# A change to a kernel

A Trainium2 kernel in raw Bass. Each change is traced through the code before it is run; then its result is given, and at the end why.

## The inputs

From the reference program:

~~~python
D_MODEL = 1024
BATCH = 1
SEQ = 256
DEPTH = 2
EPS = 1e-6
HEAD_DIM = 64
ROPE_THETA = 10000.0
BLOCK = 128
SWA_HEADS = 8
SWA_KV_HEADS = 2
SWA_WINDOW = BLOCK
DSA_HEADS = 8
DSA_KV_HEADS = 2
IDX_HEADS = 4
IDX_DIM = 64
DSA_TOPK = 256
RET_HEADS = 4
RET_KEY_DIM = 64
RET_VAL_DIM = 128
RET_CHUNK = 128
POOL_WINDOWS = (2, 4, 8, 16)
POOL_GROUP_DIM = 128
N_BRANCH = 4
BRANCH_WIDTH = 512
MEM_LEN = 256
X_HEADS = 4
X_HEAD_DIM = D_MODEL // X_HEADS
D_FF = (7 * D_MODEL) // 2
N_EXPERTS = 8
TOP_K = 2
IN_SIZES = (
    SWA_HEADS * HEAD_DIM, SWA_KV_HEADS * HEAD_DIM, SWA_KV_HEADS * HEAD_DIM,
    DSA_HEADS * HEAD_DIM, DSA_KV_HEADS * HEAD_DIM, DSA_KV_HEADS * HEAD_DIM,
    IDX_HEADS * IDX_DIM, IDX_DIM, IDX_HEADS,
    RET_HEADS * RET_KEY_DIM, RET_HEADS * RET_KEY_DIM, RET_HEADS * RET_VAL_DIM, RET_HEADS * RET_VAL_DIM,
    len(POOL_WINDOWS) * POOL_GROUP_DIM,
    N_BRANCH * D_MODEL,
)
D_IN = sum(IN_SIZES)
kernel_name = "hybrid_gated_parallel_mixer_block"
def setup_inputs(seed: int = 0) -> dict:
    key = jax.random.key(seed)
    ks = jax.random.split(key, 24)
    f32 = jnp.float32
    n_dense = (DEPTH + 1) // 2
    n_moe = DEPTH // 2
    n_pool = len(POOL_WINDOWS)
    xw = X_HEADS * X_HEAD_DIM
    def dense(k, shape, fan_in):
        return jax.random.normal(k, shape, f32) * (fan_in ** -0.5)
    def gain(k, shape, scale=0.02):
        return 1.0 + scale * jax.random.normal(k, shape, f32)
    return {
        "x": jax.random.normal(ks[0], (BATCH, SEQ, D_MODEL), f32),
        "mem": jax.random.normal(ks[1], (BATCH, MEM_LEN, D_MODEL), f32),
        "positions": jnp.arange(SEQ, dtype=jnp.int32)[None, :]
        + jax.random.randint(ks[2], (BATCH, 1), 0, 1024, dtype=jnp.int32),
        "norm_mix": gain(ks[3], (DEPTH, D_MODEL)),
        "w_in": dense(ks[4], (DEPTH, D_MODEL, D_IN), D_MODEL),
        "attn_sink": 0.5 * jax.random.normal(ks[5], (DEPTH, SWA_HEADS), f32),
        "w_branch": dense(ks[6], (DEPTH, N_BRANCH, BRANCH_WIDTH, D_MODEL), BRANCH_WIDTH),
        "w_out": dense(ks[7], (DEPTH, D_MODEL, D_MODEL), D_MODEL),
        "pool_w": dense(ks[8], (DEPTH, n_pool, POOL_GROUP_DIM, POOL_GROUP_DIM), POOL_GROUP_DIM),
        "pool_scale": gain(ks[9], (DEPTH, n_pool * POOL_GROUP_DIM), 0.1),
        "norm_cross": gain(ks[10], (DEPTH, D_MODEL)),
        "norm_mem": gain(ks[11], (DEPTH, D_MODEL)),
        "w_xq": dense(ks[12], (DEPTH, D_MODEL, xw), D_MODEL),
        "w_xkv": dense(ks[13], (DEPTH, D_MODEL, 2 * xw), D_MODEL),
        "w_xo": dense(ks[14], (DEPTH, xw, D_MODEL), xw),
        "norm_ffn": gain(ks[15], (DEPTH, D_MODEL)),
        "dense_w_gu": dense(ks[16], (n_dense, D_MODEL, 2 * D_FF), D_MODEL),
        "dense_w_down": dense(ks[17], (n_dense, D_FF, D_MODEL), D_FF),
        "router_w": dense(ks[18], (n_moe, D_MODEL, N_EXPERTS), D_MODEL),
        "moe_w_gu": dense(ks[19], (n_moe, N_EXPERTS, D_MODEL, 2 * D_FF), D_MODEL),
        "moe_w_down": dense(ks[20], (n_moe, N_EXPERTS, D_FF, D_MODEL), D_FF),
        "norm_final": gain(ks[21], (D_MODEL,)),
    }
def setup_inputs(seed=0):
    import zlib
    import numpy as np
    out = dict(_drawn_inputs(seed))
    spreads = {}
    factors = {'attn_sink': 4.372, 'norm_cross': 2.667, 'norm_final': 2.747}
    for name, (base, spread) in spreads.items():
        noise = np.random.default_rng([zlib.crc32(name.encode()), seed]).standard_normal(out[name].shape)
        drawn = base * np.exp(spread * noise) if base else spread * noise
        out[name] = __import__('jax').numpy.asarray(drawn.astype(out[name].dtype))
    for name, factor in factors.items():
        out[name] = (out[name] * factor).astype(out[name].dtype)
    return out
~~~

## The kernel

This version passes the check below. Parts that the changes do not touch are left out, as marked.

~~~python
import math
from contextlib import ExitStack
import numpy as np
import concourse.bass as bass
from concourse import mybir
F32 = mybir.dt.float32
F32R = mybir.dt.float32r
I32 = mybir.dt.int32
U32 = mybir.dt.uint32
ALU = mybir.AluOpType
ACT = mybir.ActivationFunctionType
AX = mybir.AxisListType
P = 128
EPS = 1e-6
ROPE_THETA = 10000.0
HEAD_DIM = 64
# ... lines 17 to 34 left out
ROUTE_IDS = 6
# ... lines 36 to 43 left out
RING = 36864
UNIT = 512
XUNITS = 2
XW = [2048, 1536]
ROWS = 4
# ... lines 49 to 58 left out
        for half in range(2):
# ... lines 60 to 80 left out
class Signal:
    def __init__(self, sem, steps):
        self.sem, self.steps = sem, list(steps)
    def at(self, turn, step):
        return turn * len(self.steps) + (self.steps.index(step) + 1)
# ... lines 86 to 91 left out
    pieces, freed_by, before, at = [], [], [], 0
# ... lines 93 to 127 left out
def build(nc, x_in, mem_in, positions, norm_mix, w_in, attn_sink, w_branch, w_out, pool_w, pool_scale,
          norm_cross, norm_mem, w_xq, w_xkv, w_xo, norm_ffn, dense_w_gu, dense_w_down, router_w,
          moe_w_gu, moe_w_down, norm_final, out):
    DEPTH, D = norm_mix.shape
    T = x_in.shape[1]
    NT = T // P
    KD = D // P
    E, F = moe_w_down.shape[1], moe_w_down.shape[2]
# ... lines 136 to 141 left out
    JOB = plan_job()
    PIECES, FREED_BY = plan_ring(JOB, E)
# ... lines 144 to 154 left out
    with ctx:
        def sb(name, shape, dt=F32):
            return ctx.enter_context(nc.sbuf_tensor(name, shape, dt))
        def sb_shared(name, shape, low_name, low_shape):
            with nc.sbuf_tensor(name, shape, F32) as plain:
                pass
            return plain, sb(low_name, low_shape, F32R)
        def sem(name):
            return ctx.enter_context(nc.semaphore(name))
        x = sb("x", [P, NT, D])
        tok, tok_low = sb_shared("tok", [P, NT, D], "tok_low", [P, NT * D])
        memT = sb("memT", [P, KD, T])
        with nc.sbuf_tensor("ring", [P, RING], F32) as ring:
# ... lines 168 to 184 left out
        ident = sb("ident", [P, P])
# ... lines 186 to 199 left out
        eps_sb = sb("eps_sb", [P, 1])
        ones, triu, slots_iota = (pool_m1[:, i, :] for i in range(3))
        ss = sb("ss", [P, NT])
        rt = sb("rt", [P, NT])
        rs_mix = sb("rs_mix", [P, NT])
# ... lines 205 to 210 left out
        sm = sb("sm", [P, 8])
# ... lines 212 to 260 left out
        final_gain = got
# ... lines 262 to 264 left out
        gained = flat_heads[:, 0:1024]
# ... lines 266 to 277 left out
        N_MORE = E + ROUTE_IDS
# ... lines 279 to 287 left out
        bank = [ctx.enter_context(nc.psum_tensor(f"bank{i}", [P, 512], F32)) for i in range(8)]
        gate_banks, up_banks = (bank[0:2], bank[2:4], bank[4:6]), (bank[6:8], bank[0:2], bank[2:4])
        down_banks, row_banks, pick_bank = bank[4:6], bank[6:8], bank[0]
        first_gather = [bank[4][:, 0:256], bank[5][:, 0:256], bank[6][:, 0:256], bank[7][:, 256:512]]
        logits, earlier_members = bank[7][:, 0:16], bank[7][:, 64:66]
        placed, members_of = bank[7][:, 80:96], bank[7][:, 96:112]
        def acc(c, t):
            return bank[2 * c.parity + t]
        def small(layer, name):
            return bank[4 + small_bank[layer][name]]
# ... lines 298 to 310 left out
        kv_landed = [sem(f"kv_landed{i}") for i in range(2)]
        up_landed = [sem(f"up_landed{i}") for i in range(2)]
        hi_done = sem("hi_done")
# ... lines 314 to 319 stand in the diff
        bank_free = [Signal(sem(f"bank_free{b}"), [f"{l} {s}" for l in range(DEPTH) for s in SMALL[l] if small_bank[l][s] == b])
                     for b in range(4)]
        acc_free = [Signal(sem(f"acc_free{q}"), [c.name for c in CHUNKS if c.parity == q and c.name not in ("bq", "aq", "rqk")]) for q in range(2)]
# ... lines 323 to 327 left out
        setup_free = sem("setup_free")
        norm_names = ["mix", "cross", "ffn"]
        norm_act = Signal(sem("norm_act"), [f"{n} {s}" for n in norm_names for s in ("sq", "root")])
        norm_dve = Signal(sem("norm_dve"), [f"{n} {s}" for n in norm_names for s in ("sq", "inv")])
        mem_act = Signal(sem("mem_act"), ["sq", "root"])
# ... lines 333 to 339 stand in the diff
                                        "tB0", "tB1", "mem 0", "mem 2", "mem 4", "mem 6", "m0", "m1", "m2", "m3"]
                        + [f"c{i}" for i in range(4)]
                        + ["xp00", "xp10", "xt0", "xt1", "xp01", "xp11", "xt2", "xt3"] + [f"f{i}" for i in range(4)])
        values_hi = Signal(sem("values_hi"), ["xkv2", "xkv3"])
        mem_split = Signal(sem("mem_split"), ["0", "2", "4", "6"])
        mem_scaled = sem("mem_scaled")
        turned_hi = Signal(sem("turned_hi"), TURNED)
        turned_lo = Signal(sem("turned_lo"), TURNED)
        mem_turned = Signal(sem("mem_turned"), ["w0", "w1", "w2", "w3"])
        ROPE_CHUNKS = ["idx", "bq", "kv", "aq", "rqk"]
        rope_mult = Signal(sem("rope_mult"), [f"{c}{t}" for c in ROPE_CHUNKS for t in range(NT)])
        rope_add = Signal(sem("rope_add"), [f"{c}{t}" for c in ROPE_CHUNKS for t in range(NT)])
        weigh = Signal(sem("weigh"), [f"{t} head{h}" for t in range(NT) for h in range(4)])
        rank = Signal(sem("rank"), [f"{t} {s}" for t in range(NT) for s in
# ... lines 354 to 356 left out
        soft_dve = {g: Signal(sem(f"soft_dve_{g}"), ["max", "sunk", "shift", "sink shift", "total", "inv"]
                              if g[0] == "a" else ["max", "shift", "inv"]) for g in GROUPS}
        soft_normed = sem("soft_normed")
        branch_split = Signal(sem("branch_split"), ["A", "B"])
        soft_act = {g: Signal(sem(f"soft_act_{g}"), ["exp"] + (["sink exp"] if g[0] == "a" else [])) for g in GROUPS}
        ret_act = Signal(sem("ret_act"), ["squares", "root"])
        ret_dve = Signal(sem("ret_dve"), ["inv"])
        up_added = Signal(sem("up_added"), [f"{b}{h}" for b in "CAB" for h in range(2)])
        xsoft_dve = Signal(sem("xsoft_dve"), [f"{s}{i}" for i in range(2) for s in ("max", "shift0", "shift", "inv", "normed")])
        dense_tr = Signal(sem("dense_tr"), ["tr"])
        dense_silu = Signal(sem("dense_silu"), ["silu"])
        dense_hid = Signal(sem("dense_hid"), ["hid"])
        dense_hi = Signal(sem("dense_hi"), ["hi"])
        dense_lo = Signal(sem("dense_lo"), ["lo"])
        dense_acc = Signal(sem("dense_acc"), ["half0", "half1"])
        units = [str(v) for v in range(XUNITS)]
        ffn_silu = Signal(sem("ffn_silu"), [str(g) for g in range(GROUPS_X)])
        ffn_hid = Signal(sem("ffn_hid"), units)
        ffn_tr = Signal(sem("ffn_tr"), units)
# ... lines 376 to 386 left out
        pick_copied = sem("pick_copied")
        tables_ready = sem("tables_ready")
        x_gathered = sem("x_gathered")
        first_gathered_full = sem("first_gathered_full")
# ... lines 391 to 397 stand in the diff
        groups_full = sem("groups_full")
        groups_copied = sem("groups_copied")
        first_rows = sem("first_rows")
# ... lines 401 to 410 left out
            return (b[0] + (b[1] // SLOTS + 1)) * 16
        def expert_pieces(j, o):
            return PIECES[j][o] if isinstance(j, int) and j < E else SPARE_PIECES[o]
# ... lines 414 to 423 stand in the diff
            needs = [number(plus(EXPERTS_BASE, i)) + 1 for i in slots]
            if hi > 2 * half:
                needs.append(chunk_at(DEPTH - 1, "xq3"))
            if hi > 2 * half + 8 * UNIT and lo < 2 * half + 16 * UNIT:
                needs.append(number(plus(EXPERTS_BASE, SLOTS - 1)) + 1)
            return max(needs, default=0)
        def expert_done(j, o):
            return j * len(JOB) + o + 1
        def rows_of(strip):
            return slice(strip * GROUP, (strip + 1) * GROUP)
        G0, U0, D0, D1 = 0, 8, 16, 20
        PICKS_AT = D0 + 1
# ... lines 436 to 448 left out
        def chunk_source(name, i, layer):
# ... lines 450 to 466 left out
            if name in TURNED:
                lo = int(name[-1]) * 256
                return {"k": w_xkv, "q": w_xq}[name[1]][layer, :, lo:lo + 256].rearrange("(k p) n -> p k n", p=P)
            lo = int(name[-1]) * 512
# ... lines 471 to 478 left out
        def expert_source(e, o):
            which, at = JOB[o]
            if which == "d":
                rows = P * ROWS
                return moe_w_down[0, bass.ds(e, 1), at * rows:(at + 1) * rows, :].rearrange("a (p k) n -> p (a k n)", k=ROWS)
            col = "gu".index(which) * F
            return moe_w_gu[0, bass.ds(e, 1), at * P:(at + 1) * P, col:col + F].rearrange("a p n -> p (a n)")
# ... lines 486 to 518 left out
        def _(sp):
            def start(dst, src, landed=inputs_landed):
                sp.dma_start(dst, src).then_inc(landed, 16)
            def load_block(b, src, width=UNIT):
                sp.wait_ge(block_used, number(b) + 1)
                sp.dma_start(raw[:, slot(b), :, 0:width], src).then_inc(raw_landed[slot(b)], 16)
            def load_expert(e, o, j):
                if not isinstance(j, int):
                    if SPARE_FREED_BY[o] is None:
                        sp.wait_ge(expert_used, expert_done(j - 1, len(JOB) - 1))
                    else:
                        sp.wait_ge(expert_used, expert_done(j, SPARE_FREED_BY[o]))
                elif FREED_BY[j][o] is None:
                    needs = opening_needs(o)
                    if needs[0]:
                        sp.wait_ge(block_used, needs[0])
                    if needs[1]:
# ... lines 536 to 541 stand in the diff
                    at += hi - lo
            def opening_needs(o):
                used = max(before_experts(lo, hi) for lo, hi in PIECES[0][o])
                return used, int(max(hi for lo, hi in PIECES[0][o]) > (2 * SLOTS * 4 + 16) * UNIT)
            def load_planned(n):
# ... lines 547 to 553 left out
                elif c.name[:3] in ("upA", "upB"):
                    branch, half = "ABCD".index(c.name[2]), int(c.name[3])
                    rows = w_branch[layer, branch, :, half * 512:(half + 1) * 512].rearrange("(g m d) n -> g d m n", g=2, d=64)
                    sp.wait_ge(block_used, number((0, n)) + 1)
                    sp.dma_start(raw[0:64, n % SLOTS, :, :], rows[0]).then_inc(raw_landed[n % SLOTS], 16)
                    sp.dma_start(raw[64:128, n % SLOTS, :, :], rows[1]).then_inc(up_landed[half], 16)
                elif c.name == "kv":
                    load_block((0, n), chunk_source("kv", i, layer), 256)
                    sp.dma_start(raw[:, n % SLOTS, :, 256:512], chunk_source("kv second", i, layer)).then_inc(kv_landed[i], 16)
                elif c.name in TURNED:
                    sp.wait_ge(block_used, number((0, n)) + 1)
                    sp.dma_start(turned_view(raw, (0, n)), chunk_source(c.name, i, layer)).then_inc(raw_landed[n % SLOTS], 16)
# ... lines 566 to 594 left out
            sp.wait_ge(routed, 1)
# ... lines 596 to 600 left out
            n_more = sp.value_load(route_i[0:1, N_MORE:N_MORE + 1], min_val=0, max_val=ROUTE_IDS)
# ... lines 602 to 606 left out
            sp.wait_ge(x_scaled, n_more + (E - 1))
            sp.nop()
            sp.dma_start(final_gain, norm_final.rearrange("(a d) -> a d", a=1).broadcast_to([P, D])).then_inc(final_landed, 16)
            for half in range(2):
                cols = slice(half * 512, (half + 1) * 512)
                sp.wait_ge(final_rows, 1 + half)
                sp.dma_start(out[0, 0:P, cols], tok[:, 0, cols]).then_inc(stored, 16)
            sp.wait_ge(last_rows, 1)
            sp.dma_start(out[0, P:T, 0:512], tok[:, 1, 0:512]).then_inc(stored, 16)
            sp.wait_ge(stored, 16 * 4)
        @block.gpsimd
        def _(gp):
# ... lines 619 to 631 left out
            for j in range(32):
                inv = np.float32(1.0) / np.float32(ROPE_THETA) ** (np.float32(2 * j) / np.float32(HEAD_DIM))
# ... lines 634 to 718 left out
        def _(act):
            def hi(b, width=UNIT):
# ... lines 721 to 735 left out
            def square_sum(src, junk, own, turn, step):
                act.activation(junk[:, 0, :], src[:, 0, :], ACT.Square, accum_out=ss[:, 0:1]).then_inc(own.sem, 1)
                act.wait_ge(own.sem, own.at(turn, step))
            def root_of_mean(own, other, turn, step):
                act.wait_ge(other.sem, other.at(turn, step))
                act.activation(rt[:, :], ss[:, :], ACT.Sqrt, bias=eps_sb[:, 0:1], scale=1.0 / D).then_inc(own.sem, 1)
# ... lines 742 to 744 left out
            def split_gain(layer, name, dst, kind, q):
                act.wait_ge(small_full.sem, full_at(layer, name))
                for i, k in enumerate((2 * q, 2 * q + 1)):
                    ins = act.activation(dst[:, 0, k, :], small(layer, name)[:, i * T:(i + 1) * T], ACT.Copy,
                                         scale=gain_at(layer, kind, k))
                ins.then_inc(act_hi.sem, 1)
            def split_pool(layer, i):
                act.wait_ge(small_full.sem, full_at(layer, f"pooly{i}"))
                for j in range(2):
                    g = 2 * i + j
                    ins = act.activation(stat1[:, 0, g, :], small(layer, f"pooly{i}")[:, j * T:(j + 1) * T], ACT.Copy,
                                         scale=gains[:, 64 + 4 * layer + g:65 + 4 * layer + g])
# ... lines 757 to 783 left out
            def exps(layer, g):
# ... lines 785 to 787 left out
                for h in range(8):
                    ins = act.activation(scores[:, h, 0:nk], scores[:, h, 0:nk], ACT.Exp, bias=snm[:, h:h + 1],
                                         scale=0.125, accum_out=ssum[:, h:h + 1])
# ... lines 791 to 794 left out
            def relu(layer, name, lo, nk):
                act.wait_ge(small_full.sem, full_at(layer, name))
                (act.activation(relu_sb[:, lo:4:2, 0:nk],
                                       small(layer, name)[:, 0:2 * nk].rearrange("p (h n) -> p h n", h=2), ACT.Relu,
                                       scale=0.125)).then_inc(bank_sem(layer, name), 1)
# ... lines 800 to 804 left out
            def heads_copied(layer, name):
                lo, hi_, by = head_tiles[name]
# ... lines 807 to 816 left out
            def retention_sums(layer):
                for t in range(NT):
                    act.wait_ge(small_full.sem, full_at(layer, f"ro{t}"))
                    for h in range(4):
                        ins = act.activation(o_buf[:, 0, t, h * P:(h + 1) * P], small(layer, f"ro{t}")[:, h * P:(h + 1) * P], ACT.Square,
                                             accum_out=rss[:, t, h:h + 1])
# ... lines 823 to 873 left out
            def work(layer, name, i):
# ... lines 875 to 992 left out
                elif at == ("xo1", 1):
# ... lines 994 to 996 left out
                    else:
# ... lines 998 to 1002 left out
                        act.activation(part_logits[:, :], bank[0][:, 0:T], ACT.Copy).then_inc(groups_copied, 1)
                        root_of_mean(norm_act, norm_dve, layer, "ffn sq")
            def router_rows(name, q):
                act.wait_ge(small_full.sem, full_at(1, name))
                for i, k in enumerate((2 * q, 2 * q + 1)):
                    ins = act.activation(feed_t[:, k, :], small(1, name)[:, i * T:(i + 1) * T], ACT.Copy,
                                         scale=gain_at(1, "ffn", k))
                ins.then_inc(bank_sem(1, name), 1)
            def dense_work(which, u, i):
# ... lines 1012 to 1015 left out
                if which == "g" and i == 1:
                    if u == 0:
                        act.wait_ge(norm_dve.sem, norm_dve.at(0, "ffn inv"))
# ... lines 1019 to 1053 left out
            def expert_job(j, first, last=False):
# ... lines 1055 to 1062 left out
                act.activation(turned_pick, pick_bank[:, :].rearrange("p (b t) -> p b t", b=2), ACT.Copy).then_inc(pick_copied, 1)
                act.wait_ge(expert_used, expert_done(j, len(JOB) - 1))
# ... lines 1065 to 1104 left out
            act.wait_ge(norm_dve.sem, norm_dve.at(1, "ffn inv"))
            act.activation(tok[:, 0, :], x[:, 0, :], ACT.Copy, scale=rs_ffn[:, 0:1])
            act.activation(tok[:, 1, :], x[:, 1, :], ACT.Copy, scale=rs_ffn[:, 1:2]).then_inc(tokens_act, 1)
# ... lines 1108 to 1110 left out
            act.activation(rt_exp, rt_diff, ACT.Exp).then_inc(route_act, 1)
            expert_job(0, True)
            act.wait_ge(routed, 1)
            n_jobs = act.value_load(route_i[0:1, N_MORE:N_MORE + 1], min_val=0, max_val=ROUTE_IDS) + E
# ... lines 1115 to 1128 stand in the diff
                act.activation(tok[:, 1, cols], gained[:, cols], ACT.Copy, scale=rs_mix[:, 1:2]).then_inc(last_rows, 1)
            act.wait_ge(last_rows, 2)
            act.dma_start(out[0, P:T, 512:1024], tok[:, 1, 512:1024]).then_inc(stored, 16)
        @block.vector
        def _(dve):
            def lo(b, width=UNIT):
# ... lines 1135 to 1137 left out
            def lo_planned(n):
# ... lines 1139 to 1141 left out
                lo((0, n), UNIT if layer == "dense" else c.n)
            def square_sum(src, junk, own):
                dve.scalar_tensor_tensor(out=junk[:, 1, :], in0=src[:, 1, :], scalar=1.0, in1=src[:, 1, :],
                                                op0=ALU.mult, op1=ALU.mult, accum_out=ss[:, 1:2]).then_inc(own.sem, 1)
# ... lines 1146 to 1148 left out
            def scale_of_sums(rs, own, other, turn, pre):
                dve.wait_ge(other.sem, other.at(turn, f"{pre}root"))
                dve.reciprocal(rs[:, :], rt[:, :]).then_inc(own.sem, 1)
                dve.wait_ge(own.sem, own.at(turn, f"{pre}inv"))
# ... lines 1153 to 1192 left out
            def split_rows(layer, name, k0, t):
                dve.wait_ge(act_hi.sem, act_hi.at(layer, name))
                cols = slice(t * P, (t + 1) * P)
                (dve.tensor_tensor(stat1[:, 1, k0:k0 + 4, cols],
                                          small(layer, name)[:, :].rearrange("p (k n) -> p k n", k=4),
                                          f32_of(stat1[:, 0, k0:k0 + 4, cols]), ALU.subtract)).then_inc(bank_sem(layer, name), 1)
            def split_branch(layer, letter, k0):
                for t in range(NT):
                    cols = slice(t * P, (t + 1) * P)
# ... lines 1202 to 1219 left out
            def rotate(layer, name):
# ... lines 1221 to 1225 left out
                for t in range(NT):
                    if n:
                        dve.wait_ge(rope_add.sem, rope_add.at(layer, f"{ROPE_CHUNKS[n - 1]}{t}"))
                    src, scale = acc(c, t), rs_mix[:, t:t + 1]
# ... lines 1230 to 1284 left out
            def soft_start(layer, g):
                t, sig = int(g[1]), soft_dve[g]
                nk, banks = P * (t + 1), 2 * (t + 1)
# ... lines 1288 to 1310 left out
                if g[0] == "a":
# ... lines 1312 to 1316 left out
                    dve.tensor_scalar(snm[:, :], sm[:, :], -1.0, None, ALU.mult).then_inc(sig.sem, 1)
                    dve.tensor_tensor(sds[:, :], sink_sb[:, layer, :], sm[:, :], ALU.subtract).then_inc(sig.sem, 1)
                else:
                    dve.tensor_scalar(snm[:, :], smx[:, :], -0.125, None, ALU.mult).then_inc(sig.sem, 1)
            def soft_end(layer, g):
# ... lines 1322 to 1328 left out
                dve.reciprocal(sinv[:, :], ssum[:, :]).then_inc(sig.sem, 1)
                dve.wait_ge(sig.sem, sig.at(layer, "inv"))
# ... lines 1331 to 1348 left out
            def retention_normed(layer):
                dve.wait_ge(ret_act.sem, ret_act.at(layer, "root"))
                dve.reciprocal(rrs[:, :, :], rrt[:, :, :]).then_inc(ret_dve.sem, 1)
                dve.wait_ge(ret_dve.sem, ret_dve.at(layer, "inv"))
                dve.wait_ge(acc_free[CH["rg"].parity].sem, acc_free[CH["rg"].parity].at(layer, "rg"))
                for t in range(NT):
                    for h in range(4):
                        cols = slice(h * P, (h + 1) * P)
# ... lines 1357 to 1360 left out
            def gated(layer, name, between=None):
                branch, half, c = name[2], int(name[3]), CH[name]
                cols = slice(half * 512, (half + 1) * 512)
# ... lines 1364 to 1374 left out
            def residual(layer, name):
# ... lines 1376 to 1378 left out
                for t in range(NT):
# ... lines 1380 to 1383 left out
                    xs = x[:, t, half * 512:(half + 1) * 512]
# ... lines 1385 to 1390 left out
            def cross_start(layer, i):
# ... lines 1392 to 1397 left out
                for t in range(NT):
                    cols = slice(4 * t + 2 * i, 4 * t + 2 * i + 2)
# ... lines 1400 to 1436 left out
            def work_of(layer, name, i):
# ... lines 1438 to 1446 left out
                elif at == ("bq", 0):
                    if layer == 0:
                        dve.wait_ge(mem_landed, 16)
                        scale_of_rows(tok, mem_junk, rs_mem, mem_dve, mem_act, 0, "")
                        for t in range(NT):
                            dve.tensor_scalar(tok[:, t, :], tok[:, t, :], rs_mem[:, t:t + 1], None, ALU.mult).then_inc(mem_scaled, 1)
# ... lines 1453 to 1568 left out
                elif at == ("xo0", 1):
                    residual(layer, "xo0")
                    if layer:
                        dve.wait_ge(acc_free[CH["xo0"].parity].sem, acc_free[CH["xo0"].parity].at(layer, "xo0"))
                        dve.tensor_reduce(group_sum, ident[:, :].rearrange("p (g e) -> p e g", g=4)[:, 0:8, :], AX.X, ALU.add)
                        dve.memset(bank[0][:, 0:T], 0.0).then_inc(groups_zeroed, 1)
# ... lines 1575 to 1591 left out
            def hidden_split(u, first):
                dve.wait_ge(dense_hi.sem, dense_hi.at(u, "hi"))
                for t in range(NT):
                    cols = slice(t * P, (t + 1) * P)
# ... lines 1596 to 1598 left out
            def dense_work(which, u, i):
# ... lines 1600 to 1615 left out
                if which == "d":
# ... lines 1617 to 1622 left out
                    for t in range(NT):
                        xs = x[:, t, i * 512:(i + 1) * 512]
                        ins = dve.tensor_tensor(xs, xs, bank[4 + 2 * i + t][:, :], ALU.add)
                    ins.then_inc(dense_acc.sem, 1)
            def expert_hidden(j, v, first):
# ... lines 1628 to 1632 left out
                else:
                    dve.wait_ge(expert_used, expert_done(j, D0 - 1))
# ... lines 1635 to 1659 left out
            def picks(j):
                dve.wait_ge(slots_chosen, j + 1)
                if isinstance(j, int):
# ... lines 1663 to 1668 left out
            def scattered(j):
                for i in range(2 * NT):
                    t, half = i // 2, i % 2
                    xs = x[:, t, half * 512:(half + 1) * 512]
                    dve.wait_ge(scatter_full, j * (2 * NT) + (i + 1))
                    dve.tensor_tensor(xs, xs, row_banks[half][:, :], ALU.add).then_inc(scatter_added, 1)
            def expert_job(j, first, last=False):
# ... lines 1676 to 1680 left out
                expert_hidden(j, 1, first)
                expert_turned(j, 1)
                if not last:
# ... lines 1684 to 1693 stand in the diff
                return rt_area[:, at:at + NT * n].rearrange("p (t e) -> p t e", t=NT)
            top, idx, idx_f = of_tokens(16), of_tokens(32), of_tokens(48)
            first_member, first_place, first_slot = (rt_area[:, a:a + NT] for a in (0, 2, 4))
# ... lines 1697 to 1701 left out
            order_of, numbers = ids[:, 0:E], slots_iota[:, 0:E]
# ... lines 1703 to 1821 left out
            dve.tensor_copy(gains[:, 0:16], bank[0][:, 0:16]).then_inc(setup_free, 1)
# ... lines 1823 to 1858 left out
            expert_job(0, True)
            dve.wait_ge(routed, 1)
            n_jobs = dve.value_load(route_i[0:1, N_MORE:N_MORE + 1], min_val=0, max_val=ROUTE_IDS) + E
# ... lines 1862 to 1883 stand in the diff
                x_hi, x_lo = stationary[:, 0, k, cols], stationary[:, 1, k, cols]
                wh, wl = w_hi[:, slot(b), kt, 0:n], low[:, kt, 0:n]
                pe.matmul(dst, x_hi, wh, start=start, stop=False)
                pe.matmul(dst, x_hi, wl, start=False, stop=False)
                return pe.matmul(dst, x_lo, wh, start=False, stop=stop)
            def consume(b, stationary, k0, dsts, n, first, last, low=in_place_lo, between=None, signal_rows=False):
# ... lines 1890 to 1892 left out
                for t, dst in enumerate(dsts):
                    if t and between is not None:
                        between()
                    for kt in range(4):
                        if opening and t == 0:
                            opening_piece(kt)
                        ins = product(dst[:, 0:n], stationary, k0 + kt, slice(t * P, (t + 1) * P), b, low(b), kt, n,
# ... lines 1900 to 1927 left out
            def scores_of(layer, g):
                t, q0, kt_ = int(g[1]), (5 if g[0] == "a" else 0), (4 if g[0] == "a" else 9)
                nk, banks = P * (t + 1), 2 * (t + 1)
# ... lines 1931 to 1977 left out
            def pooled(layer):
# ... lines 1979 to 1981 left out
                for i in range(2):
                    b = opened(layer, f"pool{i}")
                    for j in range(2):
                        g, at = 2 * i + j, j * T
                        cols = slice(g * P, (g + 1) * P)
# ... lines 1987 to 2012 left out
            def retention_outs(layer):
                released(layer, "rv")
                for t in range(NT):
                    b = opened(layer, f"ro{t}")
                    for h in range(4):
                        if t == 0:
                            emptied(layer, f"st{h}")
                        cols = slice(h * P, (h + 1) * P)
# ... lines 2021 to 2061 left out
            def last_feed_rows():
                names = ["f2", "f3"]
                banks = [opened(1, name) for name in names]
# ... lines 2065 to 2088 left out
            def after(layer, name, i):
# ... lines 2090 to 2092 left out
                elif at == ("idx", 0) and layer == 0:
                    pe.wait_ge(more_landed, 4 * 16)
                    b = opened(0, "gains")
                    pe.transpose(b[:, 0:56], more_rows, ident[0:56, 0:56]).then_inc(small_full.sem, 1)
# ... lines 2097 to 2215 left out
            def turned_products(layer, c, b, moving):
                pe.wait_ge(lo_done, number(b) + (1 + SLOTS))
                wh, wl = turned_view(w_hi, b), turned_view(low_in_place, b)
                for k0 in (0, 4):
# ... lines 2220 to 2223 left out
                    for j in range(2):
                        cols = slice(j * P, (j + 1) * P)
# ... lines 2226 to 2258 left out
            def dense_unit_block(which, u, i):
                b = dense_block(which, u, i)
                if which == "d":
                    if i == 0:
                        pe.wait_ge(dense_lo.sem, dense_lo.at(u, "lo"))
# ... lines 2264 to 2282 left out
            def up_products(j, o, g, v):
                which, k = JOB[o]
                dst = (gate_banks if which == "g" else up_banks)[g][v]
                b, hi = 4 * v, 4 * v + slab(v) // P
                while b < hi:
# ... lines 2288 to 2290 left out
                    cols = slice((b - 4 * v) * P, (b - 4 * v + n) * P)
# ... lines 2292 to 2308 left out
            def up_blocks_by_half(j, groups):
                for v in range(XUNITS):
                    for o in range(D0 - UP_TAIL, D0):
                        if v == 0:
                            pe.wait_ge(expert_landed[o], expert_in(j, o))
                        for g in range(groups):
# ... lines 2315 to 2317 left out
                        elif o == D0 - 1:
                            ins.then_inc(up_halved, 1)
            def down_products(j, o, groups):
                v, m0 = (0, (o - D0) * ROWS) if o < D1 else (1, (o - D1) * ROWS)
# ... lines 2322 to 2327 stand in the diff
                            ins = pe.matmul(down_banks[0][rows_of(2 * h + a), :], hidden[:, a, m0 + n, :], ring[:, at:at + 512],
                                            start=(opens and n == 0), stop=(ends and n == ROWS - 1))
                    if groups < GROUPS_X or n % 2 == 0:
                        continue
                    for a in range(2):
                        for h in range(2):
                            at = ring_at(j, o, (n - 1 + a) * D + h * 512)
                            ins = pe.matmul(down_banks[1][rows_of(2 * h + a), :], hidden[:, 2, m0 + n - 1 + a, :], ring[:, at:at + 512],
                                            start=(opens and n == 1), stop=(ends and n == ROWS - 1))
                ins.then_inc(expert_used, 1)
            def expert_ready(j, o, first):
                if o == G0 and not first:
                    pe.wait_ge(x_scaled, j)
                    pe.wait_ge(pick_copied, j)
# ... lines 2342 to 2348 left out
                elif o == D0:
                    pe.wait_ge(ffn_tr.sem, ffn_tr.at(j, "0"))
                    if not first:
                        pe.wait_ge(y_copied_act, j)
# ... lines 2353 to 2359 stand in the diff
                        ins = pe.matmul(first_gather[q][:, i * CAP:(i + 1) * CAP], tok[:, t, kt * P:(kt + 1) * P],
                                        pick[:, t, :], start=(t == 0), stop=(t == NT - 1))
                ins.then_inc(first_gathered_full, 1)
            def rows_of_next(j, groups):
                pe.wait_ge(picks_made, j + 1)
                pe.wait_ge(ffn_hid.sem, ffn_hid.at(j, "1"))
                for g in range(groups):
# ... lines 2367 to 2370 left out
                ins.then_inc(rows_full, 1)
                for b in range(2):
                    for t in range(NT):
# ... lines 2374 to 2395 stand in the diff
                        up_blocks_by_half(j, groups)
                    if D0 - UP_TAIL <= o < D0:
                        continue
                    expert_ready(j, o, first)
                    if o < D0:
                        up_block(j, o, groups, first)
                    else:
                        down_products(j, o, groups)
                    if o in SCATTER_AT and not first:
                        t = SCATTER_AT.index(o)
                        if t == 0:
                            outputs_ready(j - 1)
                        else:
                            pe.wait_ge(scatter_added, j * (2 * NT) - 2)
# ... lines 2410 to 2415 stand in the diff
            pe.transpose(bank[0][:, 0:16], gain_rows, ident[0:16, 0:16]).then_inc(setup_full, 1)
            for q in range(2):
                pe.wait_ge(x_landed[q], 16)
# ... lines 2419 to 2439 left out
            groups_of = [GROUPS_X - (JOB_ORDER[j] >= E - LIGHT) for j in range(E)] + [GROUPS_X]
            for j in range(E - 1):
                expert_job(j, j == 0, groups_of[j], groups_of[j - 1], groups_of[j + 1])
            pe.wait_ge(routed, 1)
            n_more = pe.value_load(route_i[0:1, N_MORE:N_MORE + 1], min_val=0, max_val=ROUTE_IDS)
            expert_job(E - 1, False, groups_of[E - 1], groups_of[E - 2], GROUPS_X)
            with pe.If(n_more < 1):
                scatter_last(E - 1, groups_of[E - 1])
# ... lines 2448 to 2453 stand in the diff
        "moe_w_gu", "moe_w_down", "norm_final"]
def kernel(**inputs):
    import numpy as _np
# ... lines 2457 to 2469 left out
~~~

## The check

Each version is built for the chip and then run in the instruction-level simulator with its race detector on. The run must end, and the outputs must be finite and agree with the reference within bounds. A version can fail by a data race, a semaphore race, a deadlock, NaN or inf, wrong values, a read of memory that it has not written, or a refusal by the build. The simulator fills memory that was never written with NaN and refuses most reads of bytes that still belong to an earlier tile.

## Change 1, to the kernel above

~~~diff
--- before.py
+++ after.py
@@ -314,6 +314,7 @@
         lo_done = sem("lo_done")
         block_used = sem("block_used")
         expert_landed = [sem(f"expert_landed{i}") for i in range(len(JOB))]
+        last_row_landed = [sem(f"last_row_landed{n}") for n in range(ROWS)]
         expert_used = sem("expert_used")
         up_halved = sem("up_halved")
         small_full = Signal(sem("small_full"), [f"{l} {s}" for l in range(DEPTH) for s in SMALL[l]])
@@ -333,7 +334,7 @@
         mem_dve = Signal(sem("mem_dve"), ["sq", "inv"])
         tokens_act = sem("tokens_act")
         ends_act = Signal(sem("ends_act"), ["sq0", "root0", "sq1", "root1"])
-        ends_dve = Signal(sem("ends_dve"), ["gained", "inv0", "inv1"])
+        ends_dve = Signal(sem("ends_dve"), ["sum0", "gained", "inv0", "sum1", "inv1"])
         final_rows = sem("final_rows")
         last_rows = sem("last_rows")
         act_hi = Signal(sem("act_hi"), [f"h{i}" for i in range(4)] + ["pooly0", "pooly1", "tC0", "tC1", "tA0", "tA1",
@@ -391,7 +392,6 @@
         scatter_full = sem("scatter_full")
         scatter_added = sem("scatter_added")
         last_full = sem("last_full")
-        last_added = sem("last_added")
         route_full = sem("route_full")
         rows_added = sem("rows_added")
         groups_zeroed = sem("groups_zeroed")
@@ -414,10 +414,16 @@
         def ring_at(j, o, n):
             a, b = expert_pieces(j, o)[0]
             return (a + n) % RING
+        def by_row(j, o):
+            return isinstance(j, int) and (j, o) == (E - 1, len(JOB) - 1)
         def expert_in(j, o):
+            fixed = [0 if by_row(i, o) else len(PIECES[i][o]) for i in range(E)]
             if isinstance(j, int) and j < E:
-                return 16 * sum(len(PIECES[i][o]) for i in range(j + 1))
-            return j * 16 + 16 * (sum(len(PIECES[i][o]) for i in range(E)) - (E - 1))
+                return 16 * sum(fixed[:j + 1])
+            return j * 16 + 16 * (sum(fixed) - (E - 1))
+        def row_pieces(j, o, n):
+            at = ring_at(j, o, n * D)
+            return [(at, at + D, 0)] if at + D <= RING else [(at, RING, 0), (0, at + D - RING, RING - at)]
         def before_experts(lo, hi):
             half = SLOTS * 4 * UNIT
             slots = [i for i in range(SLOTS) for a in (0, half) if a + i * 4 * UNIT < hi and lo < a + (i + 1) * 4 * UNIT]
@@ -536,6 +542,11 @@
                         sp.wait_ge(groups_full, needs[1])
                 else:
                     sp.wait_ge(expert_used, expert_done(*FREED_BY[j][o]))
+                if by_row(j, o):
+                    for n in range(ROWS):
+                        for lo, hi, at in row_pieces(j, o, n):
+                            sp.dma_start(ring[:, lo:hi], expert_source(e, o)[:, n * D + at:n * D + at + hi - lo]).then_inc(last_row_landed[n], 16)
+                    return
                 at = 0
                 for lo, hi in expert_pieces(j, o):
                     sp.dma_start(ring[:, lo:hi], expert_source(e, o)[:, at:at + hi - lo]).then_inc(expert_landed[o], 16)
@@ -1115,14 +1126,14 @@
             with act.Fori(1, n_jobs - 1) as j:
                 expert_job(j, False)
             expert_job(n_jobs - 1, False, True)
-            act.wait_ge(last_added, 2)
-            act.activation(tok[:, 0, :], x[:, 0, :], ACT.Square, accum_out=ss[:, 0:1]).then_inc(ends_act.sem, 1)
-            act.wait_ge(ends_act.sem, ends_act.at(0, "sq0"))
-            act.activation(rt[:, 0:1], ss[:, 0:1], ACT.Sqrt, bias=eps_sb[:, 0:1], scale=1.0 / D).then_inc(ends_act.sem, 1)
-            act.wait_ge(last_added, 4)
-            act.activation(tok[:, 1, :], x[:, 1, :], ACT.Square, accum_out=ss[:, 1:2]).then_inc(ends_act.sem, 1)
-            act.wait_ge(ends_act.sem, ends_act.at(0, "sq1"))
-            act.activation(rt[:, 1:2], ss[:, 1:2], ACT.Sqrt, bias=eps_sb[:, 0:1], scale=1.0 / D).then_inc(ends_act.sem, 1)
+            for t in range(NT):
+                for half in range(2):
+                    act.wait_ge(last_full, 2 * t + half + 1)
+                    ins = act.activation(tok[:, t, half * 512:(half + 1) * 512], bank[2 * t + half][:, :], ACT.Square,
+                                         accum_out=(ss, sm)[half][:, t:t + 1])
+                ins.then_inc(ends_act.sem, 1)
+                act.wait_ge(ends_dve.sem, ends_dve.at(0, f"sum{t}"))
+                act.activation(rt[:, t:t + 1], ss[:, t:t + 1], ACT.Sqrt, bias=eps_sb[:, 0:1], scale=1.0 / D).then_inc(ends_act.sem, 1)
             act.wait_ge(ends_dve.sem, ends_dve.at(0, "inv1"))
             for half in range(2):
                 cols = slice(half * 512, (half + 1) * 512)
@@ -1684,10 +1695,6 @@
                     gathered(j + 1)
                 dve.wait_ge(expert_used, expert_done(j, len(JOB) - 1))
                 dve.tensor_copy(y_sb[:, 1, :], down_banks[1][:, :]).then_inc(y_copied_dve, 1)
-            def last_scattered(t, half):
-                dve.wait_ge(last_full, 2 * t + half + 1)
-                xs = x[:, t, half * 512:(half + 1) * 512]
-                dve.tensor_tensor(xs, xs, bank[2 * t + half][:, :], ALU.add).then_inc(last_added, 1)
             def step(ins):
                 link(ins, route_dve)
             def of_tokens(at, n=8):
@@ -1862,22 +1869,28 @@
             with dve.Fori(1, n_jobs - 1) as j:
                 expert_job(j, False)
             expert_job(n_jobs - 1, False, True)
-            for t in range(NT):
-                for half in range(2):
-                    last_scattered(t, half)
-            dve.wait_ge(last_added, 4)
+            def summed(t):
+                dve.wait_ge(ends_act.sem, ends_act.at(0, f"sq{t}"))
+                dve.tensor_tensor(ss[:, t:t + 1], ss[:, t:t + 1], sm[:, t:t + 1], ALU.add).then_inc(ends_dve.sem, 1)
+            def inverted(t):
+                dve.wait_ge(ends_act.sem, ends_act.at(0, f"root{t}"))
+                dve.reciprocal(rs_mix[:, t:t + 1], rt[:, t:t + 1]).then_inc(ends_dve.sem, 1)
             dve.wait_ge(final_landed, 16)
-            dve.tensor_tensor(gained, x[:, 1, :], final_gain, ALU.mult).then_inc(ends_dve.sem, 1)
-            dve.wait_ge(ends_act.sem, ends_act.at(0, "root0"))
-            dve.reciprocal(rs_mix[:, 0:1], rt[:, 0:1]).then_inc(ends_dve.sem, 1)
+            summed(0)
+            dve.wait_ge(last_full, 4)
+            for half in range(2):
+                cols = slice(half * 512, (half + 1) * 512)
+                ins = dve.tensor_tensor(gained[:, cols], bank[2 + half][:, :], final_gain[:, cols], ALU.mult)
+            ins.then_inc(ends_dve.sem, 1)
+            inverted(0)
             dve.wait_ge(ends_dve.sem, ends_dve.at(0, "inv0"))
             for half in range(2):
                 cols = slice(half * 512, (half + 1) * 512)
-                if half:
-                    dve.wait_ge(ends_act.sem, ends_act.at(0, "root1"))
-                    dve.reciprocal(rs_mix[:, 1:2], rt[:, 1:2]).then_inc(ends_dve.sem, 1)
-                dve.scalar_tensor_tensor(out=tok[:, 0, cols], in0=x[:, 0, cols], scalar=rs_mix[:, 0:1], in1=final_gain[:, cols],
+                dve.scalar_tensor_tensor(out=tok[:, 0, cols], in0=bank[half][:, :], scalar=rs_mix[:, 0:1], in1=final_gain[:, cols],
                                          op0=ALU.mult, op1=ALU.mult).then_inc(final_rows, 1)
+                if half == 0:
+                    summed(1)
+            inverted(1)
         @block.tensor
         def _(pe):
             def product(dst, stationary, k, cols, b, low, kt, n, start, stop):
@@ -2322,6 +2335,8 @@
                 hidden = (hidden0_t, hidden1_t)[v]
                 opens, ends = o == D0, o == len(JOB) - 1
                 for n in range(ROWS):
+                    if by_row(j, o):
+                        pe.wait_ge(last_row_landed[n], 16 * len(row_pieces(j, o, n)))
                     for h in range(2):
                         for a in range(2):
                             at = ring_at(j, o, n * D + h * 512)
@@ -2353,7 +2368,8 @@
                         pe.wait_ge(y_copied_dve, j)
                 elif o == D1:
                     pe.wait_ge(ffn_tr.sem, ffn_tr.at(j, "1"))
-                pe.wait_ge(expert_landed[o], expert_in(j, o))
+                if not by_row(j, o):
+                    pe.wait_ge(expert_landed[o], expert_in(j, o))
             def gather(q):
                 for i, kt in enumerate((2 * q, 2 * q + 1)):
                     for t in range(NT):
@@ -2374,22 +2390,24 @@
                         at = (2 * b + t) * P
                         ins = pe.transpose(pick_bank[:, at:at + P], gate_pick[:, t, b * P:(b + 1) * P], ident[:, :])
                 ins.then_inc(pick_turned, 1)
-            def scatter(t, banks, full, groups):
+            def scatter(t, banks, full, groups, opens=True):
                 for b in range(groups - 1):
                     for h in range(2):
                         rows = slice(64 * h, 64 * h + 64)
                         ins = pe.matmul(banks[h][:, :], turned_pick[rows, b, t * P:(t + 1) * P], y_sb[rows, b, :],
-                                        start=(b == 0), stop=(b == groups - 2))
+                                        start=(opens and b == 0), stop=(b == groups - 2))
                         if b == groups - 2:
                             ins.then_inc(full, 1)
             def outputs_ready(j):
                 pe.wait_ge(y_copied_act, j + 1)
                 pe.wait_ge(y_copied_dve, j + 1)
                 pe.wait_ge(pick_copied, j + 1)
+            def rows_in_bank(k):
+                pe.matmul(bank[k][:, :], ident[:, :], x[:, k // 2, k % 2 * 512:(k % 2 + 1) * 512], start=True, stop=False)
             def scatter_last(j, groups):
                 outputs_ready(j)
                 for t in range(NT):
-                    scatter(t, bank[2 * t:2 * t + 2], last_full, groups)
+                    scatter(t, bank[2 * t:2 * t + 2], last_full, groups, False)
             def expert_job(j, first, groups=GROUPS_X, groups_before=GROUPS_X, groups_next=GROUPS_X):
                 for o in range(len(JOB)):
                     if o == D0 - UP_TAIL:
@@ -2410,6 +2428,10 @@
                         scatter(t, row_banks, scatter_full, groups_before)
                     if o == PICKS_AT:
                         rows_of_next(j, groups_next)
+                    if isinstance(j, int) and j == E - 1 and D0 + 2 <= o < D0 + 2 + 2 * NT:
+                        if o == D0 + 2:
+                            pe.wait_ge(pick_copied, E)
+                        rows_in_bank(o - D0 - 2)
             pe.sem_inc(block_used, SLOTS)
             pe.wait_ge(consts_ready, 1)
             pe.wait_ge(gains_landed, 16)
@@ -2448,6 +2470,9 @@
             with pe.If(n_more > 0):
                 with pe.Fori(0, n_more) as k:
                     expert_job(k + E, False)
+                pe.wait_ge(pick_copied, n_more + E)
+                for k in range(2 * NT):
+                    rows_in_bank(k)
                 scatter_last(n_more + (E - 1), GROUPS_X)
 _INS = ["x", "mem", "positions", "norm_mix", "w_in", "attn_sink", "w_branch", "w_out", "pool_w", "pool_scale",
         "norm_cross", "norm_mem", "w_xq", "w_xkv", "w_xo", "norm_ffn", "dense_w_gu", "dense_w_down", "router_w",
~~~

### Trace

1. Hunks in order.
- New semaphores `last_row_landed[0..3]`.
- `ends_dve` gains `sum0` and `sum1`: sum0=1, gained=2, inv0=3, sum1=4, inv1=5.
- `last_added` is removed.
- New `by_row` and `row_pieces`; `expert_in` drops the job (7, last).
- SP loads the last down block of job 7 row by row.
- The ACT ending squares `bank[0..3]` into `tok`, with sums in `ss` and `sm`.
- DVE `last_scattered` is removed.
- The DVE ending reads `bank[0..3]` in place of `x` and adds `sm` into `ss`.
- PE waits per row in `down_products` and skips `expert_landed` for that block.
- `scatter` gains `opens`; `rows_in_bank(k)` puts `x` into `bank[k]` by an identity matmul; `scatter_last` accumulates on top.
- `rows_in_bank` is called in job 7 at o=18..21, and again after the `Fori` when `n_more > 0`.

2. Job length. F=3584=28·128 and each down block holds `P * ROWS`=512 rows, so there are 7 down blocks. D0=16, D1=20 (2048=4·512, 1536=3·512), so o runs 16..22 and `len(JOB)`=23. E=8, and `by_row` is (7, 22).

3. Row-wise load counts. SP increments `last_row_landed[n]` by 16 per piece. PE waits for `16 * len(row_pieces(j, o, n))`, the full count, used once. For j≥8, `expert_in` is `j*16 + 16*(sum(fixed) - 7)`. At j=8, o=22 this is 16·(sum over jobs 0..6 + 1), which is the fixed pieces plus one spare piece, so the count matches. `row_pieces` uses the same `ring_at` as the PE reads. RING=36864 is a multiple of 512, so a 512-wide read does not cross the wrap when the piece start is 512-aligned; `plan_ring` is left out. The `FREED_BY` wait stands before the new branch and still guards the ring.

4. Ending semaphores. `ends_act`: sq0=1, root0=2, sq1=3, root1=4.
- ACT: waits last_full 1 and 2, gives sq0, waits sum0, gives root0, waits last_full 3 and 4, gives sq1, waits sum1, gives root1, waits inv1.
- DVE: waits sq0, gives sum0, waits last_full 4, gives gained, waits root0, gives inv0, computes row half 0, waits sq1, gives sum1, computes half 1, waits root1, gives inv1.
Each semaphore has one incrementing engine, in the listed order. No wait precedes its own cause, so there is no cycle.

5. `last_full` order. In `scatter`, the increment comes at `b == groups - 2` for h=0 and then h=1. With t=0,1 that gives 1,2,3,4 for banks 0,1,2,3, which agrees with `2 * t + half + 1`.

6. Is `x` final when `rows_in_bank` reads it at o=18..21 of job 7? Job 6's outputs are scattered inside job 7 at `SCATTER_AT` and added to `x` by DVE `scattered(6)`. The definition of `SCATTER_AT` is left out. The only new wait is `pe.wait_ge(pick_copied, E)`. The printed `pe.wait_ge(scatter_added, j * (2 * NT) - 2)` covers 26 of 28 adds, that is, only tile 0. A wait covering tile 1 may lie in the left-out lines, so the question stays open.

7. Are banks 0..3 free at o=18..21? `gate_banks` and `up_banks` use banks 0..3. PE waits for `ffn_tr "1"` only at o=20, but `rows_of_next` at `PICKS_AT`=17 waits `ffn_hid.at(j, "1")`, so the readers of unit 1 are finished by then. At o=17 the transposes write `pick_bank`=`bank[0]`, and ACT copies it with an increment of `pick_copied`. The checks `pe.wait_ge(pick_copied, j)` at G0 and `j + 1` in `outputs_ready` show that job j's copy gives j+1, so job 7's gives 8=E. That wait closes the bank 0 overwrite at o=18. Lines 2367 to 2370, which write the rows of the next job, are left out. After the loop, `pick_copied ≥ n_more + E` closes the same hazard. The x wait of step 6 is again not printed there.

8. Accumulation bits. `rows_in_bank` has `start=True` over 128 partitions and 512 columns, one full bank. The down products use banks 4 and 5, so no printed matmul clears banks 0..3 in between. `scatter` with `start=False` then adds. The operands are fp32 `ident` and `x` in SBUF, with N=512, which fits one bank. With `n_more > 0` banks 0..3 are seeded again after the loop.

9. PSUM readers at the end, ACT against DVE on banks 2 and 3.
- ACT, t=1: `act.wait_ge(last_full, 3)` then Square reading `bank[2]`; `act.wait_ge(last_full, 4)` then Square reading `bank[3]`. Before these, ACT has waited only for sum0.
- DVE: after sum0, `dve.wait_ge(last_full, 4)` and `tensor_tensor(gained[:, cols], bank[2 + half][:, :], ...)`. Before these, DVE has waited only for sq0.
Does anything order the two? DVE's first wait on sq1 is in `summed(1)`, after `gained`. ACT waits for no `gained` before its squares; its next DVE wait is sum1, after them. ACT is released by sum0 and `last_full`, DVE by sq0 and `last_full`. ACT runs one small Sqrt while DVE starts a 512-wide read of bank 2, and ACT's read of bank 2 follows at once. Both reads cover all four quadrants of banks 2 and 3. The Trainium skill, "PSUM — Partial Sum Buffer", states that two engines on one bank and quadrant at once raise a collision error, ScalarE-read against VectorE-read included, and that colliding readers get wrong data. This is an unordered PSUM bank conflict on every schedule, and an overlap in time is likely.

10. Banks 0 and 1. DVE reads them after inv0, which follows root0 and so sq0. ACT's reads of banks 0 and 1 end at sq0, because that queue is strict FIFO and the increment sits on the second Square. The DVE write of `tok[:, 0, cols]` follows ACT's junk write through the same chain. Each DVE operation has one PSUM input, which is legal.

11. SBUF at the end. `sm[:, 0:2]` is written by ACT's `accum_out` before sq{t}, and DVE reads it after that wait. Earlier softmax uses of `sm` are long past. ACT's Sqrt on `ss[:, t]` waits for sum{t}. ACT's final read of `gained` and `rs_mix[:, 1:2]` waits for inv1=5, above gained=2. Its overwrite of `tok[:, 1]` follows sq1 through sum1. The removed `last_added` waits protected `x`, which the ending no longer reads. On the `n_more = 0` path, ACT's junk write to `tok` follows `last_full`, as the earlier version's followed `last_added`.

12. Weighing. The counts and waits of steps 3 to 5 close, so no deadlock or semaphore race is expected. Steps 6 and 7 rest on left-out lines, and a fault there would also be a data race, met earlier. Step 9 rests on printed lines only: ACT and DVE read banks 2 and 3 with no order between them. The remaining doubt is whether the detector counts a read against a read as a bank conflict; the check names PSUM bank conflicts among data races. The forecast is a data race.

Verdict before the run: it fails with a data race (chance of passing: 30 in 100).

### Result

The version failed with a data race.

~~~text
PsumBankConflict: PSUM bank conflict (core 0): Activation READ(bank2) and the earlier DVE READ(bank2) both use PSUM bank 2, partitions 0-31, and nothing orders them: the earlier instruction is DVE instruction #1065 and engine Activation is only synchronized with DVE instructions through #1064.
Prior Instruction I-5187 : DVE TensorTensor wait:S[last_full]>=4 out=[dt.float32@heads_t_set:[[4352, 128], [1, 512]]] in=[dt.float32@bank2_set:[[512, 128], [1, 512]], dt.float32@gate_set:[[1024, 128], [1, 512]]] op=AluOpType.mult 
Current Instruction I-3263 : ACT Activation wait:S[last_full]>=3 out=[dt.float32@tok_set+1024:[[2048, 128], [1, 512]], dt.float32@ss_set+1:[[2, 128], [1, 1]]] in=[dt.float32@bank2_set:[[512, 128], [1, 512]], 0, 1, 0] func=ActivationFunctionType.Square 
~~~

## Trying a fix

Step 9 found this fault. ACT's Square of `bank2`, waiting for `last_full` 3, and DVE instruction #1065, the `gained` multiply waiting for `last_full` 4, both read bank 2, and ACT is synchronized with DVE only through #1064. DVE must wait for `sq1`, which also covers bank 3.

~~~diff
--- before.py
+++ after.py
@@ -1879,4 +1879,5 @@
             summed(0)
             dve.wait_ge(last_full, 4)
+            dve.wait_ge(ends_act.sem, ends_act.at(0, "sq1"))
             for half in range(2):
                 cols = slice(half * 512, (half + 1) * 512)
~~~

The `sq1` increment sits on ACT's last Square, of bank 3, so both of ACT's reads of banks 2 and 3 end before DVE reads them. ACT reaches `sq1` needing only `sum0` and `last_full`, never `gained`, so no cycle arises, and no count changes. Banks 0 and 1 are already ordered through `sq0`. What remains is a fault after this point, or one on the `n_more > 0` path, which rests partly on left-out lines; both look unlikely. Chance of passing: 86 in 100.

The patched version passed the check.

The run confirms that the new wait orders the reads of banks 2 and 3; the patched version was not run on a chip. It cures the fault. The try's "must wait for `sq1`" is too strong: an ACT wait for `gained` before its Squares with t=1 would order them too. The patch gives up overlap: both products, `inv0` and the rows of tile 0 now follow the bank 3 Square.

## Why change 1 failed

The deciding rule comes from the Trainium skill, "PSUM — Partial Sum Buffer": two engines must not access one bank and quadrant at once, read against read included. Before the change DVE alone read the last banks, in `last_scattered`, and ACT squared `x` in SBUF after `last_added`. By that page a chip would be harmed whenever the reads overlap: a collision error and mostly wrong read data.

The trace in hindsight. Step 9 decided it. One clause of step 12 is false: the check as printed lists a data race but does not name PSUM bank conflicts. The result settles the doubt of that step, since the detector reports a read against a read as a conflict. Steps 2, 3, 6 and 7 rested on left-out lines (`plan_job`, `plan_ring`, `SCATTER_AT`, part of the body of `rows_of_next`). The patched version leaves `rows_in_bank` and its waits unchanged and passed, so the open question of step 6 raised no report in that simulator run. Which `n_more` branch ran is not shown.

To carry over. When a change makes two engines access PSUM, reads included, check for each bank and quadrant that both touch that a chain of semaphore waits orders one engine's access after the other's. A shared wait on the producing matmul does not order two readers.
